# A change to a kernel

A Trainium2 kernel in raw Bass. Each change is traced through the code before it is run; then its result is given, and at the end why.

## The inputs

From the reference program:

~~~python
D_MODEL = 1024
BATCH = 1
SEQ = 512
DEPTH = 1
D_MIX = D_MODEL
D_A = D_MIX // 2
D_B = D_MIX - D_A
CHUNK = 128
H_A = 4
HD_A = D_A // H_A
H_B = 4
HD_B = D_B // H_B
CONV_W = 31
D_FF = 4 * D_MODEL
IN_COLS = 2 * D_A + 2 * D_B
EPS = 1e-6
HEAD_DIM = 64
DSA_HEADS = 8
DIFF_HEADS = 4
DIFF_DIM = 64
IDX_HEADS = 8
IDX_DIM = 64
TOPK_MAX = 256
D_FF_2 = 4 * D_MODEL
ROPE_THETA = 10000.0
Q_BLOCK = 128
NEG = -1e30
DSA_W = DSA_HEADS * HEAD_DIM
DIFF_W = DIFF_HEADS * 2 * DIFF_DIM
MIX_W = DSA_W + DIFF_W
IN_SIZES = (DSA_W, DSA_W, DSA_W,
            IDX_HEADS * IDX_DIM, IDX_DIM, IDX_HEADS,
            DIFF_W, DIFF_W, DIFF_W)
IN_COLS_2 = int(sum(IN_SIZES))
SPLIT_POINTS = tuple(int(v) for v in np.cumsum(IN_SIZES)[:-1])
f32 = jnp.float32
_drawn_inputs = setup_inputs
def setup_inputs(seed=0):
    out = dict(first_inputs(seed))
    for name, value in second_inputs(seed + 1).items():
        if name != "x":
            out[name + "_2"] = value
    return out
def setup_inputs(seed=0):
    import zlib
    import numpy as np
    out = dict(_drawn_inputs(seed))
    spreads = {}
    factors = {'sgu_ln_g': 9.54,
     'sgu_ln_b': 23.607,
     'conv_ln_b': 3.391,
     'g_post_mix_2': 3.989,
     'g_pre_mlp_2': 12.617,
     'g_post_mlp_2': 45.136,
     'g_diff_sub_2': 12.129,
     'lambda_q1_2': 43.528,
     'lambda_k1_2': 200.0,
     'lambda_q2_2': 2.781,
     'sgu_b': 3.059}
    for name, (base, spread) in spreads.items():
        noise = np.random.default_rng([zlib.crc32(name.encode()), seed]).standard_normal(out[name].shape)
        drawn = base * np.exp(spread * noise) if base else spread * noise
        out[name] = __import__('jax').numpy.asarray(drawn.astype(out[name].dtype))
    for name, factor in factors.items():
        out[name] = (out[name] * factor).astype(out[name].dtype)
    return out
~~~

## The kernel

This version passes the check below. Parts that the changes do not touch are left out, as marked.

~~~python
from contextlib import ExitStack
import math
import numpy as np
import concourse.bass as bass
from concourse import mybir
F32 = mybir.dt.float32
F32R = mybir.dt.float32r
ALU = mybir.AluOpType
ACT = mybir.ActivationFunctionType
P = 128
D = 1024
S = 512
KT = D // P
TB = S // P
FF = 4 * D
FT = FF // P
# ... lines 17 to 22 stand in the diff
DIFF_HEADS = 4
EPS = 1e-6
NEG = -1e30
TAKEN = -3e38
LAM_INIT = 0.8 - 0.6 * math.exp(0.0)
IDX_SCALE = (8 ** -0.5) * (64 ** -0.5)
ATT_SCALE = 64 ** -0.5
SLOTS = 4
WARM_MIDDLE, WARM_END = 4, 1
POOL_TILES = 2
C_GLU = 0
C_V = C_GLU + 8
C_U = C_V + 4
C_OUT1 = C_U + 4
C_FF1 = C_OUT1 + 8
# ... lines 38 to 48 left out
E_V, E_U, E_OUT1 = 8, 12, 16
E_FF1 = E_OUT1 + 16
# ... lines 51 to 54 left out
E_OUT2 = E_QA + 8
E_FF2 = E_OUT2 + 16
DIFF_TILES = DIFF_HEADS * TB
TILES = DIFF_TILES + HEADS * TB
FILL_FROM = 21
# ... lines 60 to 65 stand in the diff
        return range(0)
    doubled = (26, 30, 34, 38)
    first = n - FILL_FROM + sum(d < n for d in doubled)
    return range(first, first + 1 + (n in doubled))
def tile_of(n):
# ... lines 71 to 85 left out
def build(nc, a):
    ctx = ExitStack()
    with ctx:
# ... lines 89 to 91 left out
        def at(name, shape, dt, offset):
            return nc.alloc_sbuf_tensor_at(name, shape, dt, offset=offset)
# ... lines 94 to 97 left out
        def sem(name):
            return ctx.enter_context(nc.semaphore(name))
        x = sb("x", [P, KT, S])
        xh = sb("xh", [P, KT, S], F32R)
        xl = sb("xl", [P, KT, S], F32R)
        raw = [sb(f"raw{i}", [P, 1024]) for i in range(SLOTS)]
        wh = [sb(f"wh{i}", [P, 1024], F32R) for i in range(SLOTS)]
        wl = [sb(f"wl{i}", [P, 1024], F32R) for i in range(SLOTS)]
        uh_at = place[0]
        uh = sb("uh", [P, FH, S], F32R)
        ul_at = place[0]
        ul = sb("ul", [P, FH, S], F32R)
        ident = sb("ident", [P, P])
        ones = sb("ones", [P, P])
        center = sb("center", [P, P])
        mask = sb("mask", [P, S])
        inv = sb("inv", [P, 2])
        eps = sb("eps", [P, 1])
        cols = sb("cols", [P, NCOLS])
        rb = sb("rb", [P, S])
        ss = sb("ss", [P, S])
        sq = [sb(f"sq{i}", [P, S]) for i in range(2)]
# ... lines 120 to 131 left out
        soft = sb("soft", [P, 32])
        diff_gain = sb("diff_gain", [P, 1])
        nlam = sb("nlam", [P, 8])
        behind = place[0]
        half = FH // 2 * S * 4
        ug = at("ug", [P, 4, S], F32, uh_at + half)
        vg = at("vg", [P, TB, 512], F32, uh_at + half + 8192)
        conv_a = at("conv_a", [P, 2, S], F32, ul_at + half)
# ... lines 140 to 145 stand in the diff
        ka = at("ka", [P, 4, S], F32, uh_at)
        qd = at("qd", [P, 4, S], F32, uh_at + 8192)
        kd = at("kd", [P, 4, S], F32, uh_at + 16384)
        qa = at("qa", [P, 4, S], F32, uh_at + 24576)
        va = at("va", [P, TB, 512], F32, ul_at)
        vd = at("vd", [P, TB, 512], F32, ul_at + 8192)
        ropey = at("ropey", [P, 2, 2, S], F32, ul_at + 16384)
        probs4 = at("probs4", [P, 4, S], F32, ul_at + 24576)
# ... lines 154 to 161 left out
        probs6 = at("probs6", [P, S], F32, behind + 14336)
        probs = [probs4[:, i] for i in range(4)] + [probs5[:], probs6[:]]
        pT = [tmp[3], tmb[2]]
        relus = [sq[0], sq[1], tmb[2], tmp[3]]
        kept = [tmb[0], tmb[1], rb, ss]
        assert behind + 16384 <= nc.sbuf_usable_end, (behind + 16384, nc.sbuf_usable_end)
        bank = [ctx.enter_context(nc.psum_tensor(f"bank{i}", [P, S], F32)) for i in range(8)]
        NB = bank[7]
# ... lines 170 to 175 stand in the diff
        raw_loaded = [sem(f"raw_loaded{i}") for i in range(SLOTS)]
        high_ready, split_ready, chunk_done = sem("high_ready"), sem("split_ready"), sem("chunk_done")
        slot_open = sem("slot_open")
        half_high, half_split = sem("half_high"), sem("half_split")
        consts_ready, table_loaded, sguw_masked = sem("consts_ready"), sem("table_loaded"), sem("sguw_masked")
# ... lines 181 to 187 stand in the diff
        centered, cm_ready, head_sq, silu_ready = (
            sem("centered"), sem("cm_ready"), sem("head_sq"), sem("silu_ready"))
        u_ready, v_stats, v_std, v_factor, v_normed, v_gained, v_done = (
            sem("u_ready"), sem("v_stats"), sem("v_std"), sem("v_factor"), sem("v_normed"),
            sem("v_gained"), sem("v_done"))
        mixed, mix_used = sem("mixed"), sem("mix_used")
        mixa_high, mixa_low, mixb_high, mixb_low = (
            sem("mixa_high"), sem("mixa_low"), sem("mixb_high"), sem("mixb_low"))
        square_ready, uh_ready, ul_ready = sem("square_ready"), sem("uh_ready"), sem("ul_ready")
        natural_done, even_out_done = sem("natural_done"), sem("even_out_done")
        gain_ready, second_mean, lam_dots, x3_ready = (
            sem("gain_ready"), sem("second_mean"), sem("lam_dots"), sem("x3_ready"))
        tables_scaled, rope_step, rope_ready = sem("tables_scaled"), sem("rope_step"), sem("rope_ready")
        rope_moved = [sem("rope_moved_even"), sem("rope_moved_odd")]
# ... lines 202 to 211 left out
        def col(name, k, n=1):
            return cols[:, COLS[name] + k:COLS[name] + k + n]
# ... lines 214 to 241 left out
        def _(pool):
# ... lines 243 to 281 left out
            def split_rounds(first, last):
                with pool.Fori(first, last) as i:
                    for c in range(SLOTS):
# ... lines 285 to 288 left out
                        pool.wait_ge(high_ready, i * SLOTS + (c + 1))
                        low(c)
            def split_chunk(n):
                pool.wait_ge(raw_loaded[n % SLOTS], 16 * (n // SLOTS + 1))
                pool.wait_ge(chunk_done, n - SLOTS + 1)
                high(n % SLOTS)
                pool.wait_ge(high_ready, n + 1)
                low(n % SLOTS)
            def glu(j):
                pool.wait_ge(sig_ready, j + 1)
                pool.wait_ge(glu_ready, j)
                nc.gpsimd.tensor_tensor(gpad[:, j, PAD:], gpad[:, j, PAD:], tmb[j][:], ALU.mult).then_inc(glu_ready, 1)
            def head_low(h):
# ... lines 302 to 319 stand in the diff
                split_chunk(n)
                if n == C_OUT2 + 3:
                    for h in range(DIFF_HEADS):
                        pool.wait_ge(xh_ready, 3 * KT + h + 1)
                        nc.gpsimd.tensor_tensor(xl[:, 4 + h], kept[h][:], xh[:, 4 + h].bitcast(F32), ALU.subtract
                                                ).then_inc(xl_ready, 1)
            split_rounds(last_round + 1, C_FF2 // SLOTS + 1)
# ... lines 327 to 329 left out
            for k in range(1, KT):
                nc.gpsimd.tensor_tensor(ym[:, k], ym[:, k], rb[:], ALU.mult).then_inc(y_scaled, 1)
# ... lines 332 to 335 left out
            for j in range(POOL_TILES):
                k = KT - POOL_TILES + j
                nc.gpsimd.tensor_tensor(y[:, k], y[:, k], rb[:], ALU.mult).then_inc(pool_result, 1)
                pool.wait_ge(pool_result, 2 * j + 1)
                nc.gpsimd.tensor_tensor(x[:, k], x[:, k], y[:, k], ALU.add).then_inc(pool_result, 1)
        @block.tensor
        def _(pe):
            mm = nc.tensor.matmul
            def three(out, wh_, wl_, mh, ml, start, stop):
# ... lines 345 to 359 stand in the diff
                    s = (n0 + j) % SLOTS
                    pe.wait_ge(split_ready, n0 + j + 1)
                    for t in range(TB):
                        out = bank[(b0 + t) % 4][:]
                        ts = slice(t * P, t * P + P)
                        if j == 0:
                            pe.wait_ge(evacuated, before + t + 1)
                        for kk in range(2):
                            k = 2 * j + kk
                            ws = slice(kk * 512, kk * 512 + 512)
                            mm(out, xh[:, k, ts], wh[s][:, ws], start=k == 0, stop=False)
                            mm(out, xh[:, k, ts], wl[s][:, ws], start=False, stop=False)
                            last = mm(out, xl[:, k, ts], wh[s][:, ws], start=False, stop=k == 7)
                        if j == 3 and t < 3:
                            last.then_inc(natural_done, 1)
# ... lines 375 to 377 left out
            def several(n0, banks, operand, norm_at, norm, evacuated_before=None, lag=0):
                for turn in range(8 + lag * (len(banks) - 1)):
                    if turn == norm_at:
                        norm()
                    for c, b in enumerate(banks):
                        k = turn - lag * c
                        if not 0 <= k < 8:
                            continue
                        s = (n0 + c) % SLOTS
                        ks = slice(k * P, k * P + P)
                        pe.wait_ge(operand[0], operand[1] + k + 1)
                        if n0 + c == 0 and k == 0:
                            pe.wait_ge(half_split, 1)
                        if k == (4 if n0 + c == 0 else 0):
                            pe.wait_ge(split_ready, n0 + c + 1)
                        if k == 0 and evacuated_before is not None:
                            pe.wait_ge(evacuated, evacuated_before + c + 1)
                        last = three(bank[b][:], wh[s][:, ks], wl[s][:, ks], xh[:, k], xl[:, k], k == 0, k == 7)
                        if k == 7:
                            last.then_inc(chunk_done, 1)
            def norm_sums(i, src, which, ready, count, src2=None, at=0):
                if i >= 1 and at == 0:
                    pe.wait_ge(bc_used, i)
                pe.wait_ge(ready, count)
                for t in range(TB):
                    last = mm(NB[:, at + t:at + t + 1], src[:, t * P:t * P + P], inv[:, which:which + 1],
                              start=True, stop=True)
                if src2 is not None:
                    for t in range(TB):
                        last = mm(NB[:, 4 + t:5 + t], src2[:, t * P:t * P + P], inv[:, which:which + 1],
                                  start=True, stop=True)
                last.then_inc(sums_done, 1)
            def norm_sums_last(i, count):
                pe.wait_ge(bc_used, i)
                pe.wait_ge(sq_added, count - 1)
                pe.wait_ge(sq_ready, count)
                for t in range(TB):
                    mm(NB[:, t:t + 1], ss[:, t * P:t * P + P], inv[:, 0:1], start=True, stop=False)
                    last = mm(NB[:, t:t + 1], sq[1][:, t * P:t * P + P], inv[:, 0:1], start=False, stop=True)
                last.then_inc(sums_done, 1)
            def norm_spread(i):
                pe.wait_ge(diag_ready, i + 1)
                mm(NB[:], ones[:], diag[:].rearrange("p a b -> p (a b)"), start=True, stop=True).then_inc(bc_done, 1)
# ... lines 421 to 428 stand in the diff
                    pe.wait_ge(rows_loaded, 16)
                    pe.wait_ge(sguw_masked, 1)
                    pe.wait_ge(v_done, TB)
                pe.wait_ge(evacuated, E_U + h + 1)
                out = bank[h]
                bias = rows[:, ROW_BS + h * P:ROW_BS + h * P + P].unsqueeze(1).to_broadcast([P, TB, P])
                mm(out[:].rearrange("p (a b) -> p a b", a=TB), ident[:], bias, start=True, stop=False)
                for c in range(TB):
                    last = mm(out[:, c * P:c * P + P], vg[:, c, h * P:h * P + P], sguw[:, h],
                              start=False, stop=c == TB - 1)
                last.then_inc(mixed, 1)
            def keep_warm(turns):
                for _ in range(turns):
                    mm(bank[0][:], ones[:], mask[:], start=True, stop=True)
# ... lines 443 to 451 stand in the diff
                chunk_transposed(n % SLOTS, bank[n % 4][:], xh, xl)
            group_natural(C_V, 0, E_V - 4, between=(lambda: conv_center(0), lambda: norm_sums(1, sq[0], 1, head_sq, 1),
                                                    lambda: norm_spread(1)))
            for m in range(4):
                n = C_U + m
                pe.wait_ge(split_ready, n + 1)
                pe.wait_ge(evacuated, n - 3)
                chunk_transposed(n % SLOTS, bank[m][:], xh, xl)
                if m == 1:
                    conv_center(1)
                if m == 2:
                    norm_sums(2, sq[1], 1, head_sq, 2)
# ... lines 464 to 518 stand in the diff
                            pe.wait_ge(evacuated, r * 4 + (e0 + h * FH + c - 3))
                            chunk_transposed((up0 + c) % SLOTS, bank[c][:], xh, xl)
                    dn0 = up0 + FH
                    for c in range(4):
                        o, kk = divmod(c, 2)
                        pe.wait_ge(split_ready, dn0 + c + 1)
                        if kk == 0 and down0 + 8 * h:
                            pe.wait_ge(down_out, down0 + 8 * h + o - 1)
                        chunk_transposed((dn0 + c) % SLOTS, bank[4 + o][:], uh, ul, tiles0=8 * kk,
                                         operand=(ul_ready, ul0 + h * FH + 8 * kk) if o == 0 else None,
                                         start=kk == 0, stop=kk == 1)
                    with pe.Fori(1, 4) as r:
                        for c in range(4):
                            o, kk = divmod(c, 2)
                            pe.wait_ge(split_ready, r * 4 + (dn0 + c + 1))
                            if kk == 0:
# ... lines 535 to 541 stand in the diff
                chunk_transposed(n % SLOTS, bank[u % 4][:], xh, xl, operand=operand)
            def logits(i0):
                for i in range(i0, i0 + 4):
                    tb, h = 1 + i // HEADS, i % HEADS
# ... lines 546 to 567 left out
            for t in range(TB):
                last = nc.tensor.transpose(bank[6][:, t * 32:t * 32 + 32], tmp[3][64:96, t * P:t * P + P],
# ... lines 570 to 597 left out
            def turn(n):
# ... lines 599 to 605 left out
                for j in range(tb + 1):
                    last = nc.tensor.transpose(out[:, j * P:j * P + P], probs[2 * (n % 3)][:, j * P:j * P + P], ident[:])
                last.then_inc(turned, 1)
            def values(n):
# ... lines 610 to 625 left out
                for j in range(tb + 1):
                    last = mm(out[:, tb * P:tb * P + P], v[:, j, cs], pT[n % 2][:, j * P:j * P + P],
                              start=j == 0, stop=j == tb)
                last.then_inc(pv_done, 1)
            def out2_part(o, k, slot, out):
                pe.wait_ge(xl_ready, 3 * KT + (k + 4) % 8 + 1)
                ws = slice(k % 4 * 256 + o % 2 * P, k % 4 * 256 + o % 2 * P + P)
                return three(out[:], wh[slot][:, ws], wl[slot][:, ws], xh[:, k], xl[:, k], k % 4 == 0, k % 4 == 3)
            def out2_piece(piece):
# ... lines 635 to 643 left out
                last = out2_part(o, 4 + k, n % SLOTS, bank[(2, 7)[o % 2]])
# ... lines 645 to 676 left out
            def out2(m, ks):
# ... lines 678 to 683 left out
                for o in (2 * m, 2 * m + 1):
                    if m >= 2:
                        pe.wait_ge(evacuated, E_OUT2 + 8 + o - 3)
                    for k in ks:
                        last = out2_part(o, k, n % SLOTS, bank[OUT2_BANKS[o % 4]])
# ... lines 689 to 705 left out
        def _(act):
            A = nc.scalar.activation
# ... lines 708 to 718 left out
            squares = [0]
            def square(src, scale=1.0):
                i = squares[0]
                if i >= 2:
                    act.wait_ge(sq_added, i - 1)
                A(sq[i % 2][:], src, ACT.Square, scale=scale).then_inc(sq_ready, 1)
                squares[0] += 1
# ... lines 726 to 733 left out
            for k in range(KT):
                if k >= 2:
                    act.wait_ge(sq_added, k - 1)
                A(sq_bank[k % 2][:], x[:, k], ACT.Square).then_inc(sq_ready, 1)
# ... lines 738 to 742 left out
            def sigmoid(j):
                act.wait_ge(evacuated, 2 * j + 2)
                A(tmb[j][:], tmp[j][:], ACT.Sigmoid).then_inc(sig_ready, 1)
            def head_in(h):
                act.wait_ge(centered, h + 1)
# ... lines 748 to 758 stand in the diff
                    act.wait_ge(mixb_low, h - 1)
                else:
                    act.wait_ge(glu_ready, h + 3)
                A(tmb[2 + h % 2][:], tmp[2 + h % 2][:], ACT.Silu, scale=col("conv_g", h), bias=col("conv_lb", h)
                  ).then_inc(silu_ready, 1)
                act.wait_ge(silu_ready, h + 1)
                A(uh[:, 4 + h], tmb[2 + h % 2][:], ACT.Copy).then_inc(mixb_high, 1)
            def u_gelu(j):
                act.wait_ge(evacuated, E_U + j + 1)
                A(ug[:, j], tmp[j % 2][:], ACT.Gelu).then_inc(u_ready, 1)
# ... lines 769 to 785 left out
            A(mvs[:, :, 2:3], mvs[:, :, 1:2], ACT.Sqrt, bias=eps[:]).then_inc(v_std, 1)
            act.wait_ge(v_factor, 1)
            for t in range(TB):
                A(vg[:, t], vg[:, t], ACT.Identity, scale=mvs[:, t, 3:4], bias=mvs[:, t, 4:5]).then_inc(v_normed, 1)
            u_gelu(0)
            u_gelu(1)
            head_in(1)
            u_gelu(2)
            norm_sd(2)
            u_gelu(3)
# ... lines 796 to 812 stand in the diff
            act.dma_start(cosr[:], a["cos"]).then_inc(tables_loaded, 16)
            act.dma_start(sinr[:], a["sin"]).then_inc(tables_loaded, 16)
            def hidden(e0, u0):
                for h in range(2):
                    with act.Fori(0, FH // 4) as r:
                        for c in range(4):
                            act.wait_ge(evacuated, r * 4 + (e0 + h * FH + c + 1))
                            if u0 or h:
                                act.wait_ge(ul_ready, r * 4 + (u0 + h * FH + c - 3))
                            A(tmb[c][:], tmp[c][:], ACT.Square).then_inc(square_ready, 1)
# ... lines 823 to 862 left out
            def natural(dst, n0, before):
                for t in range(TB):
                    if t < 3:
                        act.wait_ge(natural_done, before + t + 1)
                    else:
                        act.wait_ge(chunk_done, n0 + 4)
                    A(dst[:, t], bank[(1 + t) % 4][:], ACT.Copy, scale=rn1[:, t:t + 1]).then_inc(evacuated, 1)
# ... lines 870 to 976 left out
        def _(dve):
# ... lines 978 to 985 left out
            squares = [0]
            lows = [0]
            def add_square(acc, first):
                i = squares[0]
                dve.wait_ge(sq_ready, i + 1)
                if first:
                    V.tensor_copy(acc[:], sq[i % 2][:]).then_inc(sq_added, 1)
                else:
                    dve.wait_ge(sq_added, i)
                    V.tensor_tensor(acc[:], acc[:], sq[i % 2][:], ALU.add).then_inc(sq_added, 1)
                squares[0] += 1
            def low_part(k, src, gain):
                dve.wait_ge(xh_ready, lows[0] + 1)
                V.scalar_tensor_tensor(out=xl[:, k], in0=src, scalar=gain, in1=xh[:, k].bitcast(F32),
                                       op0=ALU.mult, op1=ALU.subtract).then_inc(xl_ready, 1)
                lows[0] += 1
# ... lines 1002 to 1010 left out
            def norm_diag(i, keep=None, last_squares=False):
                dve.wait_ge(sd_ready, i + 1 if i < 8 else i - 1)
                if i:
                    dve.wait_ge(diag_ready, i)
                if last_squares:
                    squares[0] += 1
                    V.reciprocal(rn[:, 0:TB], sd[:, 0:TB]).then_inc(sq_added, 1)
                    dve.wait_ge(sq_added, squares[0])
                else:
                    link(V.reciprocal(rn[:, 0:TB], sd[:, 0:TB]))
                if keep is not None:
                    link(V.tensor_copy(keep[:], rn[:, 0:TB]))
                spread(i, rn[:, 0:TB])
# ... lines 1024 to 1030 left out
            for k in range(KT):
                dve.wait_ge(sq_ready, k + 1)
                if k == 0:
                    V.tensor_copy(ss[:], sq_bank[0][:]).then_inc(sq_added, 1)
                else:
                    dve.wait_ge(sq_added, k)
                    V.tensor_tensor(ss[:], sq_bank[k % 2][:], ss[:], ALU.add).then_inc(sq_added, 1)
# ... lines 1038 to 1040 left out
            def value(j):
                dve.wait_ge(chunk_done, C_GLU + 2 * j + 1)
                mul(gpad[:, j, PAD:], bank[(2 * j) % 4][:], rb[:]).then_inc(evacuated, 1)
            def gate(j):
                dve.wait_ge(chunk_done, C_GLU + 2 * j + 2)
                mul(tmp[j][:], bank[(2 * j + 1) % 4][:], rb[:]).then_inc(evacuated, 1)
            def glu(j):
# ... lines 1048 to 1057 stand in the diff
                    acc = conv_acc[i % 2][:]
                    src = gpad[:, j, t:t + S]
# ... lines 1060 to 1068 stand in the diff
                        ins = V.scalar_tensor_tensor(out=out, in0=src, scalar=w, in1=acc, op0=ALU.mult, op1=ALU.add)
                    ins.then_inc(conv_step, 1)
                steps[0] += taps
            def u_scale(j):
                dve.wait_ge(chunk_done, C_U + j + 1)
                dve.wait_ge(evacuated, E_U)
# ... lines 1075 to 1078 left out
                mul(tmp[j % 2][:], bank[j % 4][:], rb[:]).then_inc(evacuated, 1)
# ... lines 1080 to 1084 left out
            def head_low(h):
                dve.wait_ge(mixb_high, h + 1)
                dve.wait_ge(mixb_low, h)
                V.tensor_tensor(ul[:, 4 + h], tmb[2 + h % 2][:], uh[:, 4 + h].bitcast(F32), ALU.subtract
                                ).then_inc(mixb_low, 1)
# ... lines 1090 to 1093 left out
            def v_factors():
# ... lines 1095 to 1097 left out
                V.tensor_scalar(mvs[:, :, 4:5], mvs[:, :, 5:6], -1.0, None, ALU.mult).then_inc(v_factor, 1)
# ... lines 1099 to 1101 left out
            def gated(h):
                dve.wait_ge(mixed, h + 1)
                dve.wait_ge(u_ready, h + 1)
                if h >= 2:
                    dve.wait_ge(mixa_low, h - 1)
                mul(tmb[h % 2][:], bank[h][:], ug[:, h]).then_inc(mix_used, 1)
# ... lines 1108 to 1119 stand in the diff
            glu(0)
            conv(3)
            gate(1)
            conv(6)
            value(2)
            conv(7)
# ... lines 1126 to 1153 left out
            conv(1)
            gated(0)
            gated(1)
            gated_low(0)
            gated(2)
            gated_low(1)
            gated(3)
# ... lines 1161 to 1206 stand in the diff
                with dve.Fori(0, FH // 4) as r:
                    for c in range(4):
                        dve.wait_ge(chunk_done, r * 4 + (up0 + c + 1))
                        if u0 or h:
                            dve.wait_ge(uh_ready, r * 4 + (u0 + h * FH + c - 3))
                        V.scalar_tensor_tensor(out=tmp[c][:], in0=bank[c][:], scalar=0.0, in1=rb[:], op0=ALU.max,
                                               op1=ALU.mult).then_inc(evacuated, 1)
# ... lines 1214 to 1353 left out
            def shift(n):
# ... lines 1355 to 1359 left out
                for e in range(2 if diff else 1):
# ... lines 1361 to 1363 left out
                    V.tensor_tensor_reduce(out=probs[slot][:, 0:N], in0=bank[4 + i % 2][:, 0:N], in1=m,
                                           scale=-ATT_SCALE, scalar=3e38, op0=ALU.add, op1=ALU.min,
# ... lines 1366 to 1478 left out
def kernel(**inputs):
# ... lines 1480 to 1485 left out
    def tiles(w, n):
        k, m = w.shape
        return w.reshape(k // P, P, m // n, n).transpose(2, 1, 0, 3).reshape(m // n, P, -1)
    def natural(w):
        return w.reshape(4, 2, P, 512).transpose(0, 2, 1, 3).reshape(4, P, 1024)
# ... lines 1491 to 1494 left out
    def feed_forward(w_up, w_down):
        up, dn = tiles(w_up, P).reshape(2, FH, P, 1024), down(w_down)
        return [up[0], dn[0], up[1], dn[1]]
    w_in, w_out = f["w_in"][0], f["w_out"][0]
    u, v, val, gate = (w_in[:, 512 * i:512 * i + 512] for i in range(4))
    glu = np.stack([tiles(val, P), tiles(gate, P)], axis=1).reshape(8, P, 1024)
    w2 = f["w_in_2"][0]
# ... lines 1502 to 1508 stand in the diff
             tiles(f["w_out_2"][0][512:], 256), tiles(f["w_out_2"][0][:512], 256),
             *feed_forward(f["w_up_2"][0], f["w_down_2"][0])]
    cols = [f["norm1_g"], f["norm2_g"], f["final_g"], f["g_pre_mix_2"], f["g_post_mix_2"], f["g_pre_mlp_2"],
            f["g_post_mlp_2"], f["conv_b"], f["conv_ln_g"], f["conv_ln_b"], f["g_diff_sub_2"]]
    taps = f["conv_w"][0].reshape(TAPS, 4, P).transpose(2, 1, 0).reshape(P, 4 * TAPS)
# ... lines 1514 to 1535 left out
~~~

## The check

Each version is built for the chip and then run in the instruction-level simulator with its race detector on. The run must end, and the outputs must be finite and agree with the reference within bounds. A version can fail by a data race, a semaphore race, a deadlock, NaN or inf, wrong values, a read of memory that it has not written, or a refusal by the build. The simulator fills memory that was never written with NaN and refuses most reads of bytes that still belong to an earlier tile.

## Change 1, to the kernel above

~~~diff
--- before.py
+++ after.py
@@ -17,6 +17,7 @@
 FH = FT // 2
 TAPS = 31
 PAD = TAPS - 1
+POOL_TAPS = 10
 HEADS = 8
 HD = 64
 TOPK = 128
@@ -60,6 +61,7 @@
 SPREAD_AT = {11: 0, 12: 1, 19: 2, 21: 3}
 HIGH_AT = {18: 0, 19: 1, 20: 2, 22: 3}
 OUT2_BANKS = (0, 6, 2, 3)
+X1_BANKS = (4, 5, 6, 3)
 STEPS_AFTER = (2, 1, 1, 1, 1, 1, 1, 1)
 def pieces_at(n):
     if n < FILL_FROM:
@@ -140,6 +142,7 @@
         conv_o = at("conv_o", [P, 2, S], F32, ul_at + half + 4096)
         cm = at("cm", [P, 2, S], F32, ul_at + half + 8192)
         sguw = at("sguw", [P, 4, P], F32, ul_at + half + 12288)
+        conv_p = at("conv_p", [P, S], F32, ul_at + half + 14336)
         rows = at("rows", [P, NROWS], F32, behind)
         gpad = at("gpad", [P, 4, PAD + S], F32, behind + 7296)
         qi = at("qi", [P, 4, S], F32, uh_at)
@@ -170,6 +173,7 @@
         xg_bank = [bank[4], bank[5]]
         sq_bank = [bank[6], bank[3]]
         conv_acc = [bank[5], bank[6]]
+        x1_bank = [bank[i] for i in X1_BANKS]
         x_loaded = [sem(f"x_loaded{k}") for k in range(KT)]
         cols_loaded, rows_loaded, sguw_loaded, tables_loaded = (
             sem("cols_loaded"), sem("rows_loaded"), sem("sguw_loaded"), sem("tables_loaded"))
@@ -181,7 +185,8 @@
         sums_done, sd_ready, diag_ready, bc_done, bc_used = (
             sem("sums_done"), sem("sd_ready"), sem("diag_ready"), sem("bc_done"), sem("bc_used"))
         xh_ready, xl_ready, sq_ready, sq_added = sem("xh_ready"), sem("xl_ready"), sem("sq_ready"), sem("sq_added")
-        xg_ready = sem("xg_ready")
+        xg_ready, x1_ready, part_done, conv_pool = sem("xg_ready"), sem("x1_ready"), sem("part_done"), sem("conv_pool")
+        x1_kept, tap_ready = sem("x1_kept"), sem("tap_ready")
         evacuated, down_out = sem("evacuated"), sem("down_out")
         dve_chain = sem("dve_chain")
         sig_ready, glu_ready, conv_step = sem("sig_ready"), sem("glu_ready"), sem("conv_step")
@@ -302,18 +307,36 @@
                 pool.wait_ge(mixb_high, h + 1)
                 nc.gpsimd.tensor_tensor(ul[:, 4 + h], tmb[2 + h % 2][:], uh[:, 4 + h].bitcast(F32), ALU.subtract
                                         ).then_inc(mixb_low, 1)
+            pool_taps = [0]
+            def conv_taps(n):
+                for t in range(pool_taps[0], pool_taps[0] + n):
+                    src, w = gpad[:, 3, t:t + S], col("conv_w", 3 * TAPS + t)
+                    out = ss if t else conv_p
+                    if t == 0:
+                        pool.wait_ge(glu_ready, 4)
+                    elif t > 1:
+                        pool.wait_ge(conv_pool, t)
+                    nc.gpsimd.tensor_scalar(out[:], src, w, None, ALU.mult).then_inc(conv_pool if t == 0 else tap_ready, 1)
+                    if t:
+                        pool.wait_ge(tap_ready, t)
+                        pool.wait_ge(conv_pool, t)
+                        nc.gpsimd.tensor_tensor(conv_p[:], conv_p[:], ss[:], ALU.add).then_inc(conv_pool, 1)
+                pool_taps[0] += n
             def v_shift():
                 for t in range(TB):
                     pool.wait_ge(v_gained, t + 1)
                     nc.gpsimd.tensor_tensor(vg[:, t], vg[:, t], rows[:, ROW_LNB:ROW_LNB + S], ALU.add
                                             ).then_inc(v_done, 1)
-            after_chunk = {C_GLU + 7: lambda: glu(1), C_V + 1: lambda: glu(2), C_U: lambda: glu(3),
-                           C_U + 2: lambda: head_low(0), C_OUT1: v_shift, C_OUT1 + 3: lambda: head_low(1),
-                           C_OUT1 + 7: lambda: head_low(2)}
+            after_chunk = {C_GLU + 7: (lambda: glu(1),), C_V + 1: (lambda: glu(2),), C_U: (lambda: glu(3),),
+                           C_U + 2: (lambda: head_low(0),), C_U + 3: (lambda: conv_taps(2),),
+                           C_OUT1: (v_shift, lambda: conv_taps(2)), C_OUT1 + 1: (lambda: conv_taps(2),),
+                           C_OUT1 + 2: (lambda: conv_taps(2),),
+                           C_OUT1 + 3: (lambda: head_low(1), lambda: conv_taps(POOL_TAPS - 8)),
+                           C_OUT1 + 7: (lambda: head_low(2),)}
             for n in range(SLOTS, C_FF1):
                 split_chunk(n)
-                if n in after_chunk:
-                    after_chunk[n]()
+                for job in after_chunk.get(n, ()):
+                    job()
             last_round = (C_OUT2 + 3) // SLOTS
             split_rounds(C_FF1 // SLOTS, last_round)
             for n in range(last_round * SLOTS, last_round * SLOTS + SLOTS):
@@ -345,15 +368,15 @@
                 mm(out, wh_, mh, start=start, stop=False)
                 mm(out, wh_, ml, start=False, stop=False)
                 return mm(out, wl_, mh, start=False, stop=stop)
-            def chunk_transposed(s, out, mh, ml, operand=None, tiles0=0, start=True, stop=True, halfway=None, at=3):
+            def chunk_transposed(s, out, mh, ml, operand=None, tiles0=0, start=True, stop=True, hooks={}):
                 for k in range(8):
                     if operand is not None:
                         pe.wait_ge(operand[0], operand[1] + k + 1)
                     ks = slice(k * P, k * P + P)
                     last = three(out, wh[s][:, ks], wl[s][:, ks], mh[:, tiles0 + k], ml[:, tiles0 + k],
                                  start and k == 0, stop and k == 7)
-                    if k == at and halfway is not None:
-                        halfway()
+                    if k in hooks:
+                        hooks[k]()
                 last.then_inc(chunk_done, 1)
             def group_natural(n0, b0, before, between=()):
                 for j in range(4):
@@ -421,8 +444,11 @@
             def conv_center(h):
                 if h:
                     pe.wait_ge(cm_ready, h)
-                pe.wait_ge(conv_step, (h + 1) * TAPS)
+                pe.wait_ge(conv_step, (h + 1) * TAPS - (POOL_TAPS if h == 3 else 0))
                 mm(bank[4][:], center[:], conv_a[:, h % 2], start=True, stop=False)
+                if h == 3:
+                    pe.wait_ge(conv_pool, POOL_TAPS)
+                    mm(bank[4][:], center[:], conv_p[:], start=False, stop=False)
                 mm(bank[4][:], center[:], conv_o[:, h % 2], start=False, stop=True).then_inc(centered, 1)
             def mix_tokens(h):
                 if h == 0:
@@ -443,9 +469,9 @@
             pe.wait_ge(consts_ready, 11)
             several(C_GLU, (0, 1), (xl_ready, 0), -1, None, lag=2)
             pe.wait_ge(split_ready, 3)
-            chunk_transposed(2, bank[2][:], xh, xl, halfway=lambda: norm_sums(0, ss, 0, sq_added, KT), at=4)
+            chunk_transposed(2, bank[2][:], xh, xl, hooks={4: lambda: norm_sums(0, ss, 0, sq_added, KT)})
             pe.wait_ge(split_ready, 4)
-            chunk_transposed(3, bank[3][:], xh, xl, halfway=lambda: norm_spread(0), at=1)
+            chunk_transposed(3, bank[3][:], xh, xl, hooks={1: lambda: norm_spread(0)})
             for n in range(C_GLU + 4, C_V):
                 pe.wait_ge(split_ready, n + 1)
                 pe.wait_ge(evacuated, n - 3)
@@ -464,55 +490,84 @@
             norm_spread(2)
             for h in range(4):
                 mix_tokens(h)
-            def out1(side, m, ks):
-                n = C_OUT1 + 4 * side + m
-                pe.wait_ge(split_ready, n + 1)
-                for o in range(2):
-                    out = 2 * m + o
-                    b = (0, 1, 2, 3, 5, 6, 2, 3)[out] if side else out % 4
-                    if ks[0] == 0 and not side and out < 4:
-                        pe.wait_ge(mix_used, out + 1)
-                    elif ks[0] == 0 and side and m == 2:
-                        pe.wait_ge(conv_step, 4 * TAPS)
-                    elif ks[0] == 0:
-                        pe.wait_ge(evacuated, E_OUT1 + (out + 5 if side else out - 3))
-                    for k in ks:
-                        pe.wait_ge((mixa_low, mixb_low)[side], k + 1)
-                        ws = slice(k * 256 + o * P, k * 256 + o * P + P)
-                        last = three(bank[b][:], wh[n % SLOTS][:, ws], wl[n % SLOTS][:, ws],
-                                     uh[:, 4 * side + k], ul[:, 4 * side + k], k == 0, k == 3)
-                if ks[-1] == 3:
+            def out1_first(o):
+                n = C_OUT1 + o // 2
+                if o % 2 == 0:
+                    pe.wait_ge(split_ready, n + 1)
+                if o < 4:
+                    pe.wait_ge(mix_used, o + 1)
+                else:
+                    pe.wait_ge(evacuated, E_OUT1 + o - 3)
+                for k in range(4):
+                    pe.wait_ge(mixa_low, k + 1)
+                    ws = slice(k * 256 + o % 2 * P, k * 256 + o % 2 * P + P)
+                    last = three(bank[o % 4][:], wh[n % SLOTS][:, ws], wl[n % SLOTS][:, ws], uh[:, k], ul[:, k],
+                                 k == 0, k == 3)
+                if o % 2:
                     last.then_inc(chunk_done, 1)
-            for m in range(4):
-                out1(0, m, range(4))
-                if m == 2:
+            def out1_heads(o, ks):
+                for k in ks:
+                    c, i = divmod(3 * o + k, 8)
+                    n = C_OUT1 + 4 + c
+                    pe.wait_ge(split_ready, n + 1)
+                    if k == 0:
+                        pe.wait_ge(evacuated, E_OUT1 + o + 5)
+                    pe.wait_ge(mixb_low, k + 1)
+                    ws = slice(i * P, i * P + P)
+                    last = three(bank[o % 4][:], wh[n % SLOTS][:, ws], wl[n % SLOTS][:, ws],
+                                 uh[:, 4 + k], ul[:, 4 + k], k == 0, k == 2)
+                    if 3 * o + k in (5, 15, 23):
+                        last.then_inc(chunk_done, 1)
+                    elif k == 2:
+                        last.then_inc(part_done, 1)
+            def out1_last(o):
+                n = C_OUT1 + 7
+                if o == 0:
+                    pe.wait_ge(split_ready, n + 1)
+                    pe.wait_ge(mixb_low, 4)
+                if o == 3:
+                    pe.wait_ge(evacuated, E_OUT1 + 2 * KT)
+                if o >= 4:
+                    pe.wait_ge(xl_ready, KT + o - 3)
+                ws = slice(o * P, o * P + P)
+                last = three(bank[X1_BANKS[o % 4]][:], wh[n % SLOTS][:, ws], wl[n % SLOTS][:, ws], uh[:, 7], ul[:, 7],
+                             True, True)
+                last.then_inc(chunk_done if o == 7 else part_done, 1)
+            for o in range(8):
+                out1_first(o)
+                if o == 4:
                     conv_center(2)
-            norm_sums(3, sq[0], 1, head_sq, 3)
-            out1(1, 0, range(2))
-            norm_spread(3)
-            out1(1, 1, range(2))
-            out1(1, 0, range(2, 3))
-            out1(1, 1, range(2, 3))
+                if o == 5:
+                    norm_sums(3, sq[0], 1, head_sq, 3)
+                if o == 6:
+                    norm_spread(3)
+            for o in range(4):
+                out1_heads(o, range(2))
             conv_center(3)
-            out1(1, 2, range(3))
+            for o in range(4):
+                out1_heads(o, range(2, 3))
             norm_sums(4, sq[1], 1, head_sq, 4)
+            out1_heads(4, range(3))
             norm_spread(4)
-            for m in range(3):
-                out1(1, m, range(3, 4))
-            out1(1, 3, range(4))
+            for o in range(5, 8):
+                out1_heads(o, range(3))
+            for o in range(8):
+                out1_last(o)
             def feed_forward(c0, e0, down0, xl0, ul0, i, squares, together):
                 for h in range(2):
                     up0 = c0 + 2 * FH * h
                     first = 0
                     if h == 0:
                         first = 1
-                        several(up0, range(together), (xl_ready, xl0), 7, lambda: norm_sums(i, ss, 0, sq_added, squares),
-                                evacuated_before=e0 - 4)
+                        several(up0, range(together), (xl_ready, xl0), -1, None, evacuated_before=e0 - 4)
+                        norms = {1: lambda: norm_sums(i, ss, 0, sq_added, squares), 5: lambda: norm_spread(i)}
                         for c in range(together, 4):
                             pe.wait_ge(split_ready, up0 + c + 1)
                             pe.wait_ge(evacuated, e0 + c - 3)
+                            if c == 3 and i == 5:
+                                pe.wait_ge(xl_ready, xl0 + KT)
                             chunk_transposed((up0 + c) % SLOTS, bank[c][:], xh, xl,
-                                             halfway=(lambda: norm_spread(i)) if c == together else None)
+                                             hooks=norms if c == together else {})
                     with pe.Fori(first, FH // 4) as r:
                         for c in range(4):
                             pe.wait_ge(split_ready, r * 4 + (up0 + c + 1))
@@ -535,7 +590,7 @@
                                 pe.wait_ge(down_out, r * 2 + (down0 + 8 * h + o - 1))
                             chunk_transposed((dn0 + c) % SLOTS, bank[4 + o][:], uh, ul, tiles0=8 * kk,
                                              start=kk == 0, stop=kk == 1)
-            feed_forward(C_FF1, E_FF1, 0, KT, 0, 5, 2 * KT, 2)
+            feed_forward(C_FF1, E_FF1, 0, KT, 0, 5, 2 * KT, 3)
             def project(n, u, operand=None):
                 pe.wait_ge(split_ready, n + 1)
                 pe.wait_ge(evacuated, E_P2 + u - 3)
@@ -748,11 +803,8 @@
                 if h >= 2:
                     act.wait_ge(bc_used, h)
                     act.wait_ge(sums_done, h)
+                A(sq[h % 2][:], bank[4][:], ACT.Square).then_inc(head_sq, 1)
                 A(cm[:, h % 2], bank[4][:], ACT.Copy).then_inc(cm_ready, 1)
-                act.wait_ge(cm_ready, h + 1)
-                if h < 2:
-                    act.wait_ge(sq_added, KT)
-                A(sq[h % 2][:], cm[:, h % 2], ACT.Square).then_inc(head_sq, 1)
             def head_out(h):
                 act.wait_ge(bc_used, h + 2)
                 if h >= 2:
@@ -796,17 +848,20 @@
             head_out(1)
             for h in range(4):
                 a_high(h)
+            A(soft[:, 0:1], eps[:], ACT.Sqrt).then_inc(table_loaded, 1)
             head_in(2)
             norm_sd(3)
             head_out(2)
+            A(soft[:, 0:1], eps[:], ACT.Sqrt).then_inc(table_loaded, 1)
             head_in(3)
             norm_sd(4)
             head_out(3)
+            A(soft[:, 0:1], eps[:], ACT.Sqrt).then_inc(table_loaded, 1)
             for k in range(KT):
-                act.wait_ge(evacuated, E_OUT1 + 8 + k + 1)
-                A(xh[:, k], x[:, k], ACT.Copy, scale=col("norm2", k)).then_inc(xh_ready, 1)
-                if k == 0:
-                    act.wait_ge(sums_done, 5)
+                act.wait_ge(x1_ready, k + 1)
+                A(xh[:, k], x1_bank[k % 4][:], ACT.Copy, scale=col("norm2", k)).then_inc(xh_ready, 1)
+                A(x[:, k], x1_bank[k % 4][:], ACT.Copy).then_inc(x1_kept, 1)
+                act.wait_ge(x1_kept, k + 1)
                 square(x[:, k])
             norm_sd(5)
             norm_rb(5, rb)
@@ -1048,10 +1103,12 @@
                 dve.wait_ge(sig_ready, j + 1)
                 mul(gpad[:, j, PAD:], gpad[:, j, PAD:], tmb[j][:]).then_inc(glu_ready, 1)
             steps = [0]
+            DVE_TAPS = [(j, t) for j in range(4) for t in range(POOL_TAPS if j == 3 else 0, TAPS)]
             def conv(taps):
                 for i in range(steps[0], steps[0] + taps):
-                    j, t = divmod(i, TAPS)
-                    if t == 0:
+                    j, t = DVE_TAPS[i]
+                    first = t - (POOL_TAPS if j == 3 else 0)
+                    if first == 0:
                         dve.wait_ge(glu_ready, j + 1)
                     if t == TAPS - 2 and j >= 2:
                         dve.wait_ge(centered, j - 1)
@@ -1060,9 +1117,9 @@
                     w = col("conv_w", j * TAPS + t)
                     if i >= 2:
                         dve.wait_ge(conv_step, i - 1)
-                    if t == 0:
+                    if first == 0:
                         ins = V.tensor_scalar(acc, src, w, col("conv_b", j), ALU.mult, ALU.add)
-                    elif t == 1:
+                    elif first == 1:
                         ins = V.tensor_scalar(acc, src, w, None, ALU.mult)
                     else:
                         out = (conv_o if t % 2 else conv_a)[:, j % 2] if t >= TAPS - 2 else acc
@@ -1108,12 +1165,27 @@
             def gated_low(h):
                 dve.wait_ge(mixa_high, h + 1)
                 V.tensor_tensor(ul[:, h], tmb[h % 2][:], uh[:, h].bitcast(F32), ALU.subtract).then_inc(mixa_low, 1)
-            def out1(k, side):
-                dve.wait_ge(chunk_done, C_OUT1 + 4 * side + k // 2 + 1)
-                if side:
-                    dve.wait_ge(evacuated, E_OUT1 + KT)
-                b = (0, 1, 2, 3, 5, 6, 2, 3)[k] if side else k % 4
-                V.tensor_tensor(x[:, k], bank[b][:], x[:, k], ALU.add).then_inc(evacuated, 1)
+            def out1_first(k):
+                dve.wait_ge(chunk_done, C_OUT1 + k // 2 + 1)
+                V.tensor_tensor(x[:, k], bank[k % 4][:], x[:, k], ALU.add).then_inc(evacuated, 1)
+            def out1_heads(k):
+                if k == 1:
+                    dve.wait_ge(chunk_done, C_OUT1 + 5)
+                elif k == 7:
+                    dve.wait_ge(chunk_done, C_OUT1 + 7)
+                else:
+                    dve.wait_ge(part_done, k + 1 - (k > 1))
+                dve.wait_ge(evacuated, E_OUT1 + KT)
+                V.tensor_tensor(x[:, k], bank[k % 4][:], x[:, k], ALU.add).then_inc(evacuated, 1)
+            def out1_last(k):
+                if k == 7:
+                    dve.wait_ge(chunk_done, C_OUT1 + 8)
+                else:
+                    dve.wait_ge(part_done, 6 + k + 1)
+                if k == 0:
+                    dve.wait_ge(evacuated, E_OUT1 + 2 * KT)
+                out = x1_bank[k % 4][:]
+                V.tensor_tensor(out, out, x[:, k], ALU.add).then_inc(x1_ready, 1)
             value(0)
             gate(0)
             value(1)
@@ -1161,46 +1233,55 @@
             gated_low(2)
             conv(2)
             gated_low(3)
-            out1(0, 0)
+            conv(6)
+            out1_first(0)
+            conv(3)
+            out1_first(1)
+            conv(3)
+            out1_first(2)
+            conv(3)
+            out1_first(3)
+            conv(1)
+            conv(3)
+            out1_first(4)
+            conv(3)
+            out1_first(5)
+            conv(2)
+            norm_diag(3)
+            out1_first(6)
             conv(4)
-            out1(1, 0)
-            conv(4)
-            out1(2, 0)
-            conv(4)
-            out1(3, 0)
-            conv(4)
-            out1(4, 0)
-            conv(5)
-            out1(5, 0)
-            conv(3)
-            norm_diag(3)
-            out1(6, 0)
-            conv(3)
             head_scale(2)
-            out1(7, 0)
-            conv(20)
-            assert steps[0] == 4 * TAPS
+            out1_first(7)
+            conv(9)
+            assert steps[0] == 4 * TAPS - POOL_TAPS
+            for k in range(4):
+                out1_heads(k)
             norm_diag(4)
+            out1_heads(4)
             head_scale(3)
+            out1_heads(5)
             head_low(3)
+            out1_heads(6)
+            out1_heads(7)
             def x1_low(k):
-                low_part(k, x[:, k], col("norm2", k))
-            for k in range(4):
-                out1(k, 1)
-            x1_low(0)
-            x1_low(1)
-            add_square(ss, True)
-            out1(4, 1)
-            out1(5, 1)
-            add_square(ss, False)
-            for k in range(2, 6):
+                dve.wait_ge(x1_kept, k + 1)
+                low_part(k, x1_bank[k % 4][:], col("norm2", k))
+            def x1_square(k):
+                i = squares[0]
+                dve.wait_ge(sq_ready, i + 1)
+                if k == 0:
+                    V.tensor_copy(NB[:], sq[i % 2][:]).then_inc(sq_added, 1)
+                else:
+                    dve.wait_ge(sq_added, i)
+                    V.tensor_tensor(NB[:] if k < KT - 1 else ss[:], sq[i % 2][:], NB[:], ALU.add).then_inc(sq_added, 1)
+                squares[0] += 1
+            out1_last(0)
+            out1_last(1)
+            for k in range(KT):
+                if k < KT - 2:
+                    out1_last(k + 2)
                 x1_low(k)
-                add_square(ss, False)
-            out1(6, 1)
-            out1(7, 1)
-            for k in (6, 7):
-                x1_low(k)
-                add_square(ss, False)
+                x1_square(k)
             norm_diag(5)
             dve.wait_ge(bc_used, 6)
             def hidden(h, e0, u0, up0):
@@ -1502,7 +1583,9 @@
     at = np.cumsum([0, 512, 512, 512, 512, 64, 8, 512, 512, 512])
     q_a, k_a, v_a, q_i, k_i, w_i, q_d, k_d, v_d = (w2[:, at[i]:at[i + 1]] for i in range(9))
     idxk = np.concatenate([k_i, w_i, np.zeros((D, P - 72), f32)], axis=1)
-    parts = [glu, natural(v), tiles(u, P), tiles(w_out[:512], 256), tiles(w_out[512:], 256),
+    parts = [glu, natural(v), tiles(u, P), tiles(w_out[:512], 256),
+             w_out[512:896].reshape(3, P, 8, P).transpose(2, 0, 1, 3).reshape(3, 8, P, P).transpose(0, 2, 1, 3).reshape(3, P, -1),
+             w_out[896:].reshape(1, P, -1),
              *feed_forward(f["w_ff1"][0], f["w_ff2"][0]),
              tiles(idxk, P), tiles(halves(q_i), P), tiles(halves(q_d), P), tiles(halves(k_d), P), natural(v_d),
              natural(v_a), tiles(halves(q_a), P), tiles(halves(k_a), P),
~~~

### Trace

1. The hunks, in order.
   - `POOL_TAPS = 10` and `X1_BANKS = (4, 5, 6, 3)` are new.
   - `conv_p` is placed at `ul_at + half + 14336`, 2048 bytes per partition.
   - `x1_bank` and the semaphores `x1_ready, part_done, conv_pool, x1_kept, tap_ready` are new.
   - GpSimd gets `conv_taps` (gpad tile 3, `ss`, `conv_p`), and `after_chunk` becomes tuples.
   - `chunk_transposed` takes `hooks`; `conv_center(3)` adds a matmul on `conv_p`.
   - `out1` becomes `out1_first` (banks 0-3), `out1_heads` (banks 0-3) and `out1_last` (banks 4, 5, 6, 3). The norm work in `feed_forward` moves, and `together` is 3 in the first call.
   - ScalarE squares `bank[4]` directly, runs three dummy Sqrts into `soft`, and reads x1 from PSUM.
   - VectorE's tap list is shortened, its order changes, and the squares accumulate in `NB`.
   - The host packing of `w_out[512:]` changes.

2. Placement of `conv_p`. `half` = 8·512·4 = 16384. `sguw` is 4·128·4 = 2048 bytes, covering 12288 to 14336, so `conv_p` takes 14336 to 16384. That is exactly tile 15 of `ul`, whose 16 tiles total 32768 bytes. The mixer uses `ul[:, 0..7]` only. No overlap and no growth.

3. GpSimd taps, by hand.
   - t=0 waits `glu_ready` 4, writes `conv_p`, and makes `conv_pool` 1.
   - t=1 writes `ss` (`tap_ready` 1), waits `tap_ready` 1 and `conv_pool` 1, adds, and makes `conv_pool` 2.
   - t=2 waits `conv_pool` 2 before rewriting `ss`, so the old `ss` has been read. t=9 ends at `conv_pool` 10.
   - The jobs give 2+2+2+2+(10−8) = 10 taps. All operands are SBUF, as GpSimd needs.

   Is `ss` still wanted? Its earlier reader is `norm_sums(0, ss, ...)`. `glu_ready` 4 follows products with `rb`, which come from that norm. The printed lines show no other use before x1; omitted lines cannot be checked.

4. VectorE taps. Before this block the old total was 124 − (4+4+4+4+5+3+3+20 = 47) = 77. The new calls give 6+3+3+3+1+3+3+2+4+9 = 37, and 77+37 = 114 = `4 * TAPS - POOL_TAPS`.
   - For j=3, i = 93 + (t−10). t=10 is i=93 on `conv_acc[1]`; t=11 is i=94 on `conv_acc[0]`.
   - t=29 is i=112 (`conv_acc[0]`, into `conv_o`) and t=30 is i=113 (`conv_acc[1]`, into `conv_a`). Each parity chain is unbroken, and the bias enters once through `first == 0`.
   - `conv_center(3)` waits 124−10 = 114, then `conv_pool` 10. The three matmuls sum all 31 taps.

5. `head_in`: Square now reads `bank[4]` before the Copy. Could PE overwrite `bank[4]` during Square, given that `conv_center` waits only `cm_ready`? Each `norm_sums(h+1)` waits `head_sq` h+1 on PE before the next `conv_center`, so both readers are awaited. The removed `sq_added` wait guarded nothing shown: the first norm squares into `sq_bank`, not `sq`. For h ≥ 2, `sums_done` h still covers the previous reader of `sq`.

6. `out1_first` on PE: o=0..3 wait `mix_used`, and o=4..7 wait `E_OUT1 + o - 3`, which is `E_OUT1` + 1..4. Is there a cycle with `conv_center(2)` after o=4? It needs `conv_step` 93. VectorE reaches 77+6+3+3+3+1 = 93 before `out1_first(4)`, whose `chunk_done` C_OUT1+3 comes from o=5. `norm_diag(3)` precedes `out1_first(6)` on VectorE, while PE runs `norm_spread(3)` between o=6 and o=7. No cycle.

7. `out1_heads`: index 3o+k. Issue order is 0,1,3,4,6,7,9,10, then 2,5,8,11, then 12 to 23. The last issued in chunk 0 (indices 0-7) is 5, in chunk 1 is 15, in chunk 2 is 23, which are exactly the `chunk_done` points. `part_done` rises at o=0,2,3,4,5,6, giving 1..6. VectorE waits 1 for k=0, `chunk_done` C_OUT1+5 for k=1, 2..6 for k=2..6, and C_OUT1+7 for k=7. These agree.

   The four open groups sit in four separate banks. The Trainium skill's PSUM page limits a `first_mm` clear to its own bank, so no partial sum loses its bits.

8. Does GpSimd's `head_low(2)` close a cycle? It follows `split_chunk(C_OUT1+7)`, which waits `chunk_done` C_OUT1+4. That comes from `out1_first(7)`, not from the heads that wait for `mixb_low` 3. `conv_center(3)` needs only `mixb_low` 2 behind it on PE, and `conv_taps` ends after C_OUT1+3. Then `norm_sums(4)`, o=4 (evacuated E_OUT1+9 from `out1_heads(0)`), and `norm_spread(4)` match VectorE's `norm_diag(4)` before `out1_heads(4)`. `head_low(3)` gets `mixb_high` 4 without waiting for `out1_last`. No deadlock.

9. `out1_last` banks. Bank 4 was last read by `head_in(3)`, which precedes `mixb_low` 4. Banks 5 and 6 held tap sums, finished at `conv_step` 114. Bank 3 waits evacuated E_OUT1+16, which is 8 first plus 8 heads. o=4 reuses bank 4 after `xl_ready` 9; `low_part(0)` waits `x1_kept` 1, after both ScalarE reads. Thus o=7 reuses bank 3 after `xl_ready` 12. VectorE waits `part_done` 7..13, then `chunk_done` C_OUT1+8.

10. The x1 pipeline.
    - VectorE runs `out1_last` 0, 1, then k=0: `out1_last(2)`, low 0, square 0. At k=2, `out1_last(4)` needs low 0, already issued. At k=5, `out1_last(7)` needs low 3, issued at k=3.
    - ScalarE's square index is 8+k (total `2 * KT`); at k=2 it waits `sq_added` 9, made by square 0. No cycle.
    - `square` reads `x` after `x1_kept`.
    - The removed `sums_done` 5 wait is supplied by `norm_sd(4)`, which needs those sums.

11. `NB` as accumulator. Its last broadcast is consumed by `head_scale(3)`, earlier on VectorE. Each add has one PSUM input, `NB`, and one SBUF input, `sq`, which the PSUM page permits. k=7 writes `ss` and makes `sq_added` 16; `norm_sums(5)` waits 16 before writing `NB`. GpSimd's last use of `ss` precedes this through `conv_pool` 10 and the norm chain.

12. `feed_forward`: banks 0, 1, 2 wait evacuated e0−3, e0−2, e0−1, the heads 4, 5, 6. c=3 uses bank 3, and evacuated e0 alone would miss x1; `pe.wait_ge(xl_ready, xl0 + KT)` for i == 5 covers it. `norm_sums` runs at k=1 and `norm_spread` at k=5, and `diag_ready` does not depend on that chunk ending. Down banks 4-6 follow `xl_ready` 16. `E_FF1` still equals `E_OUT1 + 16`.

13. Packing: `w_out[512:896]` becomes [o,k,p,c], flattened to 3o+k, then [chunk,p,i,c], which matches `divmod(3 * o + k, 8)`. `w_out[896:]` gives columns o·128, used with `uh[:, 7]`. Correct.

14. The Sqrt dummies write `soft`, which is consumed only in later phases as far as shown. Any waiter on `table_loaded` or on the old `conv_step` total in omitted lines is not visible.

15. Forecast: every printed count and bank handover agrees. The riskiest new access is reuse of bank 3 by the feed-forward after x1, closed by `pe.wait_ge(xl_ready, xl0 + KT)`. What remains is an unseen user of `ss` or waiter on `table_loaded`. The version is expected to pass.

Verdict before the run: it passes the check (chance of passing: 80 in 100).

### Result

The version passed the check. It also gave the right result on a Trainium2 chip.

## Why change 1 passed

A near version failed with a data race:

~~~text
PsumBankConflict: PSUM bank conflict (core 0): DVE READ(bank4) and the earlier Activation READ(bank4) both use PSUM bank 4, partitions 0-31, and nothing orders them: the earlier instruction is Activation instruction #77 and engine DVE is only synchronized with Activation instructions through #75.
Prior Instruction I-5012 : ACT Activation wait:S[sq_added]>=7 out=[dt.float32@sq0_75_set:[[512, 128], [1, 512]]] in=[dt.float32@bank4_set:[[512, 128], [1, 512]], 0, 1, 0] func=ActivationFunctionType.Square  update:S[sq_ready]++1
[cut]
~~~

From that version to this one:

~~~diff
--- before.py
+++ after.py
@@ -529,5 +529,5 @@
                     pe.wait_ge(evacuated, E_OUT1 + 2 * KT)
                 if o >= 4:
-                    pe.wait_ge(sq_added, KT + o - 3)
+                    pe.wait_ge(xl_ready, KT + o - 3)
                 ws = slice(o * P, o * P + P)
                 last = three(bank[X1_BANKS[o % 4]][:], wh[n % SLOTS][:, ws], wl[n % SLOTS][:, ws], uh[:, 7], ul[:, 7],
@@ -566,5 +566,5 @@
                             pe.wait_ge(evacuated, e0 + c - 3)
                             if c == 3 and i == 5:
-                                pe.wait_ge(sq_ready, squares)
+                                pe.wait_ge(xl_ready, xl0 + KT)
                             chunk_transposed((up0 + c) % SLOTS, bank[c][:], xh, xl,
                                              hooks=norms if c == together else {})
@@ -862,5 +862,6 @@
                 A(xh[:, k], x1_bank[k % 4][:], ACT.Copy, scale=col("norm2", k)).then_inc(xh_ready, 1)
                 A(x[:, k], x1_bank[k % 4][:], ACT.Copy).then_inc(x1_kept, 1)
-                square(x1_bank[k % 4][:])
+                act.wait_ge(x1_kept, k + 1)
+                square(x[:, k])
             norm_sd(5)
             norm_rb(5, rb)
@@ -1264,4 +1265,5 @@
             out1_heads(7)
             def x1_low(k):
+                dve.wait_ge(x1_kept, k + 1)
                 low_part(k, x1_bank[k % 4][:], col("norm2", k))
             def x1_square(k):
@@ -1275,7 +1277,8 @@
                 squares[0] += 1
             out1_last(0)
+            out1_last(1)
             for k in range(KT):
-                if k < KT - 1:
-                    out1_last(k + 1)
+                if k < KT - 2:
+                    out1_last(k + 2)
                 x1_low(k)
                 x1_square(k)
~~~

The easiest place to break is the x1 hand-off, where ScalarE and VectorE both read `x1_bank[k % 4]`. The Trainium skill's PSUM page says two engines on one bank and quadrant collide, reads against reads included.

Here ScalarE reads the bank twice, with the Copy into `xh` and the Copy into `x`; the second increments `x1_kept`. `x1_low` runs `dve.wait_ge(x1_kept, k + 1)` before `low_part` reads the bank. Squaring then reads SBUF: `act.wait_ge(x1_kept, k + 1)`, `square(x[:, k])`. So VectorE starts after ScalarE's last read, and PE reuses the bank only after `xl_ready`.

The near version had a third ScalarE read, `square(x1_bank[k % 4][:])`, and `x1_low` had only the `xh_ready` wait in `low_part`. Its message names a Square on bank 4 waiting `sq_added` >= 7, which is the square of k=0 (index 8). It is Activation instruction #77, while DVE is synchronized through #75, which fits the `xh` Copy two instructions earlier. The DVE read of bank 4 is likely `low_part(0)`; the message prints no DVE instruction id.

The trace in hindsight. The forecast was right. Step 9 held the deciding line, "`low_part(0)` waits `x1_kept` 1, after both ScalarE reads", but used it only for PE's reuse of bank 4. No step tested ScalarE's reads against VectorE's.

Step 12 is false in "Down banks 4-6": `bank[4 + o]` with `o, kk = divmod(c, 2)` and four values of c gives banks 4 and 5.

Step 3 on earlier users of `ss` and step 14 on waiters of `table_loaded` and `soft` rested on left-out lines; the pass settles these for the simulator, and the chip gave the right result. The other counts recompute.

To carry over. When a change keeps a result in PSUM for two engines to read, check that the second engine waits for the first engine's last read of that bank, and count read against read as a collision.
